# A change to a kernel

A Trainium2 kernel in raw Bass for eight cores. Each change is traced through the code before it is run; then its result is given, and at the end why.

## The inputs

From the reference program:

~~~python
D_MODEL = 1024
BATCH = 4
SEQ = 4096
DEPTH = 2
PLE_DIM = 256
POOL_WINDOWS = (2, 4, 8, 16)
N_POOL_GROUPS = 4
POOL_WIDTH = D_MODEL
POOL_GROUP_DIM = POOL_WIDTH // N_POOL_GROUPS
SGU_WIDTH = D_MODEL
SGU_CHUNK = 128
SGU_GROUPS = 8
SGU_GROUP_DIM = SGU_WIDTH // SGU_GROUPS
N_BRANCH = 2
IN_WIDTH = POOL_WIDTH + 2 * SGU_WIDTH + N_BRANCH * D_MODEL
D_FF = 4 * D_MODEL
EPS = 1e-6
kernel_name = "hybrid_pool_sgu_gated_block"
def setup_inputs(seed: int = 0) -> dict:
    key = jax.random.key(seed)
    ks = jax.random.split(key, 24)
    def nrm(k, shape, scale):
        return jax.random.normal(k, shape, jnp.float32) * scale
    def gain(k, shape):
        return 1.0 + 0.05 * jax.random.normal(k, shape, jnp.float32)
    L, D = DEPTH, D_MODEL
    return {
        "x": nrm(ks[0], (BATCH, SEQ, D), 1.0),
        "p": nrm(ks[1], (DEPTH, BATCH, SEQ, PLE_DIM), 1.0),
        "pre_mix_g": gain(ks[2], (L, D)),
        "w_in": nrm(ks[3], (L, D, IN_WIDTH), D ** -0.5),
        "b_in": nrm(ks[4], (L, IN_WIDTH), 0.02),
        "pool_w": nrm(ks[5], (L, N_POOL_GROUPS, POOL_GROUP_DIM, POOL_GROUP_DIM), POOL_GROUP_DIM ** -0.5),
        "pool_scale": gain(ks[6], (L, POOL_WIDTH)),
        "sgu_ln_g": gain(ks[7], (L, SGU_WIDTH)),
        "sgu_ln_b": nrm(ks[8], (L, SGU_WIDTH), 0.02),
        "sgu_w_s": nrm(ks[9], (L, SGU_GROUPS, SGU_CHUNK, SGU_CHUNK), SGU_CHUNK ** -0.5),
        "sgu_b_s": 1.0 + 0.1 * jax.random.normal(ks[10], (L, SGU_GROUPS, SGU_CHUNK), jnp.float32),
        "w_pa": nrm(ks[11], (L, POOL_WIDTH, D), POOL_WIDTH ** -0.5),
        "w_pb": nrm(ks[12], (L, SGU_WIDTH, D), SGU_WIDTH ** -0.5),
        "w_o": nrm(ks[13], (L, D, D), D ** -0.5),
        "post_mix_g": gain(ks[14], (L, D)),
        "pre_ffn_g": gain(ks[15], (L, D)),
        "w_ff1": nrm(ks[16], (L, D, D_FF), D ** -0.5),
        "w_ff2": nrm(ks[17], (L, D_FF, D), D_FF ** -0.5),
        "post_ffn_g": gain(ks[18], (L, D)),
        "w_ple_gate": nrm(ks[19], (L, D, D), D ** -0.5),
        "w_ple_proj": nrm(ks[20], (L, PLE_DIM, D), PLE_DIM ** -0.5),
        "post_ple_g": gain(ks[21], (L, D)),
    }
~~~

## The kernel

This version passes the check below. Parts that the changes do not touch are left out, as marked.

~~~python
import numpy as np
import concourse.bass as bass
import concourse.mybir as mybir
from contextlib import ExitStack
from concourse.bass_utils import run_bass_kernel_spmd
F32 = mybir.dt.float32
BF16 = mybir.dt.bfloat16
AF = mybir.ActivationFunctionType
ALU = mybir.AluOpType
D = 1024
L = 2
NCORES = 8
OWN = 2048
HALO = 128
NTOK = OWN + HALO
TT = 512
NTILE = 4
OWN0 = 32
COLS = OWN0 + TT
EPS = 1e-6
NBLK = 36
NCONST = L * 96 + 128 + 80
NWBUF = 4
BLK = 4096
SHORT_POOLW, SHORT_PROJ = 10, 34
V_PREMIX, V_POSTMIX, V_PREFFN, V_POSTFFN, V_POSTPLE, V_PSCALE, V_LNG, V_LNB = range(8)
POOL_WINDOWS = (2, 4, 8, 16)
SHORT_BLKS = (SHORT_POOLW, SHORT_PROJ)
SEM_NS = 90.0
TABLE_NS = 1300.0
HOLD_NS = 400.0
SWITCH_NS = 2500.0
ROUNDS = 8
NS_COL = 0.417
class Res:
    __slots__ = ("w", "rs", "const")
    def __init__(self, const=False):
        self.w = None
        self.rs = []
        self.const = const
class Op:
    __slots__ = ("i", "eng", "fns", "ns", "deps", "sem", "inc", "table", "nominal", "late", "tok", "users",
                 "left", "ready", "end", "due")
    def __init__(self, i, eng, fns, ns, deps, sem, inc, table, nominal, late):
        self.i, self.eng, self.fns, self.ns, self.deps = i, eng, fns, ns, deps
        self.sem, self.inc, self.table, self.nominal, self.late = sem, inc, table, nominal, late
        self.tok = None
        self.users = []
        self.left = 0
        self.ready = 0.0
        self.end = 0.0
        self.due = 0.0
class Prog:
    ENG = ("pe", "act", "dve", "pool", "sp")
    FREE = ("act", "dve")
    def __init__(self):
        self.ops = []
        self.semh = {}
        self.clock = 0.0
        self.spans = []
        self.q = {k: [] for k in self.ENG}
    def add_sem(self, key, handle):
        self.semh[key] = handle
    def _record(self, eng, fns, ns, reads, writes, sem, inc, table=None, late=0.0):
        deps = set()
        for r in reads:
# ... lines 67 to 83 left out
    def op(self, eng, ns, fn, reads=(), writes=(), table=None, late=0.0):
        return self._record(eng, [fn], ns, reads, writes, eng, 1, table, late)
    def group(self, fns, ns, reads=(), writes=()):
        return self._record("pe", fns, ns, reads, writes, "pe", 1)
    def dma(self, eng, sem, fn, ns, reads=(), writes=()):
        return self._record(eng, [fn], ns, reads, writes, sem, 16)
    def _links(self):
        for o in self.ops:
            o.users = []
        for o in self.ops:
            for d in o.deps:
                d.users.append(o)
# ... lines 96 to 187 left out
        def may(o):
            if o.table is None or o.table == table:
                return o.ready
            return max(o.ready, table_end + HOLD_NS)
# ... lines 192 to 248 left out
    def build(self, final_eng, final):
        order = self._schedule()
        cnt = {}
        for k in self.ENG:
            for o in order[k]:
                cnt[o.sem] = cnt.get(o.sem, 0) + o.inc
                o.tok = (o.sem, cnt[o.sem])
        for k in self.ENG:
            seen = {}
            q = self.q[k]
            for o in order[k]:
                self._waits(k, o.deps, seen, q)
                q.extend(o.fns[:-1])
                s = self.semh[o.sem]
                q.append(lambda e, fn=o.fns[-1], s=s, n=o.inc: fn(e).then_inc(s, n))
            if k == final_eng:
                self._waits(k, final, seen, q)
    def _waits(self, k, deps, seen, q):
        need = {}
        for d in deps:
            key, val = d.tok
            if key == "pe" and k == "pe":
                continue
            if seen.get(key, 0) >= val:
                continue
            if need.get(key, 0) < val:
                need[key] = val
        for key, val in need.items():
            seen[key] = val
            s = self.semh[key]
            q.append(lambda e, s=s, val=val: e.wait_ge(s, val))
def R(n, const=False):
    return [Res(const) for _ in range(n)]
def act_ns(n, psum, ptrs=0):
    return (136.0 if psum else 190.0) + 0.833 * n + 93.0 * ptrs
def dve_ns(n, psum, rate=1.0):
    return (115.0 if psum else 185.0) + 1.042 * n / rate
def build_nc():
    nc = bass.Bass("TRN2", target_bir_lowering=False)
    xT = nc.dram_tensor("xT", [128, 8, NTOK], F32, kind="ExternalInput").ap()
    pT = nc.dram_tensor("pT", [L, 128, 2, NTOK], F32, kind="ExternalInput").ap()
    wst = nc.dram_tensor("wst", [L, NBLK, 128, BLK], F32, kind="ExternalInput").ap()
    cpack_d = nc.dram_tensor("cpack", [128, NCONST], F32, kind="ExternalInput").ap()
    bvrow_d = nc.dram_tensor("bvrow", [2, L * 1024], F32, kind="ExternalInput").ap()
    wsT_d = nc.dram_tensor("wsT", [128, L * 1024], F32, kind="ExternalInput").ap()
    bsbc_d = nc.dram_tensor("bsbc", [128, L * 1024], F32, kind="ExternalInput").ap()
    outT = nc.dram_tensor("outT", [128, 8, OWN], F32, kind="ExternalOutput").ap()
    P = Prog()
    with ExitStack() as es:
        def sb(name, shape, dt):
            return es.enter_context(nc.sbuf_tensor(name, shape, dt))
        WB = sb("WB", [128, NWBUF, BLK], BF16)
        BF = sb("BF", [128, 1024], F32)
        WSB = sb("WSB", [128, 1024], BF16)
        VB2 = sb("VB2", [2, L * 1024], BF16)
        CPACK = sb("CPACK", [128, NCONST], F32)
        CV = CPACK[:, 0:L * 64]
        BIN = CPACK[:, L * 64:L * 96]
        CM = CPACK[:, L * 96:L * 96 + 128]
        PC = CPACK[:, L * 96 + 128:NCONST]
        ONEB = sb("ONEB", [128, 128], BF16)
        ONEF = sb("ONEF", [128, 128], F32)
        EPSC = sb("EPSC", [128, 1], F32)
        EPSD = sb("EPSD", [128, 1], F32)
        TMP = sb("TMP", [128, 3, 528], F32)
        S1 = sb("S1", [128, COLS], F32)
        S2 = sb("S2", [128, COLS], F32)
        ZH = sb("ZH", [128, L, 8, 16], F32)
        T16 = sb("T16", [128, 16], F32)
        ST = sb("ST", [128, 2, 2, 6], F32)
        MVA = sb("MVA", [128, 2, 5, 2], F32)
        RSTD = sb("RSTD", [128, 2, 5], F32)
        NMR = sb("NMR", [128, 2, 5], F32)
        PS = es.enter_context(nc.psum_tensor("PS", [128, 8, 512], F32))
        for key in Prog.ENG + ("cst", "bv", "ws", "bs", "xh", "f0", "f1", "f2", "f3") + tuple("w%d" % i for i in range(NWBUF)):
            P.add_sem(key, es.enter_context(nc.semaphore("s_" + key)))
        rW, rPS, rTMP, rST = R(NWBUF), R(8), R(3), R(2)
        rBF, rWSB, rVB2, rS1, rS2, rT16 = (Res() for _ in range(6))
        rZH = [R(8) for _ in range(L)]
        rC, rOne = Res(), Res()
        rRSTD, rNMR = Res(), Res()
        class Stream:
            def __init__(self, s):
                self.s = s
                n = "AB"[s]
                self.xoff = 16 if s == 0 else 32
                self.X = sb("X" + n, [128, 8, COLS - self.xoff], F32)
                self.rX = R(8)
                self.off, self.U, self.rU, self.cb = [], [], [], []
                for i in range(7):
                    off = (0 if i in (0, 6) else 16) if s == 0 else 32
                    self.off.append(off)
                    self.rU.append(R(8))
                    self.cb.append((COLS - off) * 2)
                both = sb("U56" + n, [128, 8 * (2 * COLS - self.off[5] - self.off[6])], BF16)
                w5 = 8 * (COLS - self.off[5])
                for i in range(7):
                    if i == 5:
                        self.U.append(both[:, 0:w5])
                    elif i == 6:
                        self.U.append(both[:, w5:w5 + 8 * (COLS - self.off[6])])
                    else:
                        self.U.append(sb("U%d%s" % (i, n), [128, 8 * (COLS - self.off[i])], BF16)[:, :])
                self.RB = sb("RB" + n, [128, COLS - self.xoff], F32)
                self.rRB = Res()
# ... lines 354 to 358 left out
                for key in ("x", "o", "p", "e0", "e1"):
                    P.add_sem(key + n, es.enter_context(nc.semaphore("s_" + key + n)))
            def u(self, i, c, a, b):
                w = COLS - self.off[i]
                o = self.off[i]
                return self.U[i][:, c * w + a - o: c * w + b - o]
            def rr(self, i, b0, b1):
                cb = self.cb[i]
                return self.rU[i][b0 // cb: (b1 - 1) // cb + 1]
            def flat(self, i, b0, n, dt=F32):
                ap = self.U[i][:, b0 // 2: b0 // 2 + n * (2 if dt == F32 else 1)]
                return ap.bitcast(F32) if dt == F32 else ap
            def f(self, units, c, a, b, nch=1):
                i = units[c // 4]
                w = COLS - self.off[i]
                ap = self.U[i][:, :].bitcast(F32).rearrange("p (c t) -> p c t", c=4)
                q = c % 4
                res = self.rU[i][2 * q: 2 * (q + nch)]
                o = self.off[i]
                if nch == 1:
                    return ap[:, q, a - o: b - o], res
                return ap[:, q:q + nch, a - o: b - o], res
            def x(self, c, a, b):
                return self.X[:, c, a - self.xoff: b - self.xoff]
            def rb(self, a, b):
                return self.RB[:, a - self.xoff: b - self.xoff]
        SA, SB = Stream(0), Stream(1)
# ... lines 386 to 388 left out
        STREAMS = (SA, SB)
        psn = [0]
        def banks(n):
            b = psn[0]
            if b + n > 8:
                b = 0
            psn[0] = (b + n) % 8
            return list(range(b, b + n))
        tmn = [0]
        def tmp():
            t = tmn[0]
            tmn[0] = (t + 1) % 3
            return t
        def blocks(a, b):
            n = b - a
            if n <= 512:
                return [(a, n)]
            h = n // 2
            return [(a, h), (a + h, h)]
        def ps(bks, cbl):
            w = cbl[0][1]
            if len(bks) == 1:
                return PS[:, bks[0], 0:w]
            return PS[:, bks[0]:bks[0] + 2, 0:w]
        def sv(ap, cbl):
            return ap if len(cbl) == 1 else ap.rearrange("p (b w) -> p b w", b=2)
        stream = [(l, j) for _ in range(NTILE // 2) for l in range(L) for j in range(NBLK)]
        wstate = {"issued": 0, "cons": 0}
        def w_issue(behind=()):
            i = wstate["issued"]
            if i >= len(stream):
                return
            l, j = stream[i]
            b = i % NWBUF
            n = 2048 if j in SHORT_BLKS else BLK
            P.dma("pool", "w%d" % b,
                  lambda e: e.dma_start(out=WB[:, b, 0:n], in_=wst[l, j, :, 0:n]), 1.6 * n, reads=list(behind), writes=[rW[b]])
            wstate["issued"] += 1
        def w_take(n):
            i = wstate["cons"]
            wstate["cons"] += n
            return [(i + j) % NWBUF for j in range(n)]
        def cv(l, vi, c):
            col = (l * 8 + vi) * 8 + c
            return CV[:, col:col + 1]
        P.dma("sp", "cst", lambda e: e.dma_start(out=CPACK[:], in_=cpack_d), 700.0, writes=[rC])
        P.op("dve", 100.0, lambda e: e.memset(ONEB[:], 1.0), writes=[rOne])
        P.op("dve", 100.0, lambda e: e.memset(ONEF[:], 1.0), writes=[rOne])
        P.op("dve", 100.0, lambda e: e.memset(EPSC[:], EPS), writes=[rOne])
        P.op("act", 200.0, lambda e: e.activation(out=EPSD[:], in_=EPSC[:], func=AF.Ln), reads=[rOne], writes=[Res()], table="ln")
        rC.const = rOne.const = True
        XH = SA.flat(5, 0, 1024).rearrange("p (c t) -> p c t", c=8)
        rXH = SA.rr(5, 0, 4096)
        HH = SA.flat(2, 4224, 1024, BF16).rearrange("p (c t) -> p c t", c=8)
        rHH = SA.rr(2, 4224, 6272)
        SQH = SA.flat(3, 2112, 1024, BF16).rearrange("p (c t) -> p c t", c=8)
        rSQH = SA.rr(3, 2112, 4160)
        RBH = SA.flat(3, 4224, 128)
        rRBH = SA.rr(3, 4224, 4736)
        NTH = SA.flat(1, 4224, 1024, BF16)
        rNTH = SA.rr(1, 4224, 6272)
        VTH = SA.flat(4, 4224, 1024)
        rVTH = SA.rr(4, 4224, 8320)
        def load_x(S, t):
            a = OWN0 if t else 16
            c0 = HALO + t * TT - (OWN0 - a)
            n = COLS - a
            P.dma("sp", "xA" if S.s == 0 else "xB", lambda e: e.dma_start(
                out=S.X[:, :, a - S.xoff: COLS - S.xoff], in_=xT[:, :, c0:c0 + n]), 12000.0, writes=S.rX)
        def load_first():
            for d in range(4):
                P.dma("sp", "f%d" % d, lambda e, d=d: e.dma_start(
                    out=SA.X[:, 2 * d:2 * d + 2, :], in_=xT[:, 2 * d:2 * d + 2, HALO - 16:HALO + TT]), 2000.0,
                    writes=SA.rX[2 * d:2 * d + 2])
            P.dma("sp", "xh", lambda e: e.dma_start(out=XH, in_=xT[:, :, 0:HALO]), 2000.0, writes=rXH)
            w_issue(SA.rX[4:6])
            load_x(SB, 1)
            for _ in range(NWBUF - 1):
                w_issue(rXH)
        def load_x_early(S, t):
            c0 = HALO + t * TT
            for h in range(2):
                i = 5 + h
                o = S.off[i]
                ap = S.U[i][:, :].bitcast(F32).rearrange("p (c t) -> p c t", c=4)
                P.dma("sp", "e%d" % h + "AB"[S.s], lambda e, h=h, ap=ap, o=o: e.dma_start(
                    out=ap[:, :, OWN0 - o: COLS - o], in_=xT[:, 4 * h:4 * h + 4, c0:c0 + TT]), 6000.0, writes=S.rU[i])
# ... lines 476 to 514 left out
        def tail_ones(sq, rsq, cbl):
            bks = banks(len(cbl))
            for dc in range(8):
                fns = [lambda e, bk=bk, dc=dc, c0=c0, w=w: e.matmul(
                    PS[:, bk, 0:w], ONEB[:], sq(dc, c0, c0 + w), start=(dc == 0), stop=(dc == 7))
                    for bk, (c0, w) in zip(bks, cbl)]
                P.group(fns, sum(w for _, w in cbl) * NS_COL, reads=[rOne] + rsq(dc), writes=[rPS[bk] for bk in bks])
            return bks
        def rsqrt_of(dst, rdst, bks, cbl):
            n = sum(w for _, w in cbl)
            P.op("act", act_ns(n, True, 1), lambda e: e.activation(
                out=sv(dst, cbl), in_=ps(bks, cbl), func=AF.Ln, bias=EPSC[:, 0:1], scale=1.0 / D),
                reads=[rPS[bk] for bk in bks] + [rOne], writes=[rdst], table="ln")
            P.op("act", act_ns(n, False), lambda e: e.activation(out=dst, in_=dst, func=AF.Exp, scale=-0.5),
                 reads=[rdst], writes=[rdst], table="ln")
        class Pass:
            def __init__(self, S, st, l):
                self.S, self.l = S, l
                self.t = 2 * st + S.s
                self.halo = self.t == 0
                self.zr = ((0 if l == 0 else 16) if self.halo else OWN0, COLS)
                self.r = (16 if (self.halo and l == 0) else OWN0, COLS)
                self.cbs = blocks(*self.r)
                self.zcbs = blocks(*self.zr)
                self.n = self.r[1] - self.r[0]
                self.early = st > 0 and l == 0
                self.last = l == L - 1
            def sq(self, dc, a, b):
                return self.S.u(1, dc, a, b)
            def rsq(self, dc):
                return [self.S.rU[1][dc]]
            def xin(self, dc, a, b):
                if self.early:
                    return self.S.f((5, 6), dc, a, b)
                return self.S.x(dc, a, b), [self.S.rX[dc]]
            def premix_squares(self):
                a, b = (16, COLS) if self.halo else (OWN0, COLS)
                for dc in range(8):
                    xi, rx = self.xin(dc, a, b)
                    P.op("act", act_ns(b - a, False), lambda e, dc=dc, xi=xi: e.activation(
                        out=self.sq(dc, a, b), in_=xi, func=AF.Square), reads=rx, writes=self.rsq(dc))
            def premix_norm(self):
                S, l = self.S, self.l
                a, b = (16, COLS) if self.halo else (OWN0, COLS)
                cbl = blocks(a, b)
                bks = tail_ones(self.sq, self.rsq, cbl)
                rsqrt_of(S.rb(a, b), S.rRB, bks, cbl)
                for dc in range(8):
                    xi, rx = self.xin(dc, a, b)
                    P.op("dve", dve_ns(b - a, False), lambda e, dc=dc, xi=xi: e.scalar_tensor_tensor(
                        out=S.u(0, dc, a, b), in0=xi, scalar=cv(l, V_PREMIX, dc), in1=S.rb(a, b),
                        op0=ALU.mult, op1=ALU.mult), reads=rx + [S.rRB, rC], writes=[S.rU[0][dc]])
            def halo_norm(self):
# ... lines 568 to 581 left out
                P.op("dve", dve_ns(128, False), lambda e: e.tensor_copy(out=h3[:, :, 0:16], in_=HH[:, :, 96:112]),
                     reads=rHH, writes=S.rU[0])
            def fm(self, b, rhs, rrhs, nk, evac, cbl=None, fis=range(4), kstride=512, kouter=False, perk=False,
                   after=None):
                cbl = cbl or self.cbs
                n = sum(w for _, w in cbl)
                fis = list(fis)
                def mm(bk, k, fi, c0, w):
                    return lambda e: e.matmul(PS[:, bk, 0:w], WB[:, b, k * kstride + fi * 128: k * kstride + (fi + 1) * 128],
                                              rhs(k, c0, c0 + w), start=(k == 0), stop=(k == nk - 1))
                if kouter:
                    per = 4 // len(cbl)
                    for s0 in range(0, len(fis), per):
                        sub = fis[s0:s0 + per]
                        bkm = {fi: banks(len(cbl)) for fi in sub}
                        allb = [rPS[bk] for fi in sub for bk in bkm[fi]]
                        for k in range(nk):
                            fns = [mm(bkm[fi][ci], k, fi, c0, w) for fi in sub for ci, (c0, w) in enumerate(cbl)]
                            P.group(fns, n * len(sub) * NS_COL, reads=[rW[b]] + rrhs(k), writes=allb)
                            if k % 2 and k < nk - 1:
                                yield
                        for fi in sub:
                            evac(fi, bkm[fi])
                        yield
                    return
                for idx, fi in enumerate(fis):
                    bks = banks(len(cbl))
                    wr = [rPS[bk] for bk in bks]
                    step = 1 if (perk and idx == 0) else 8
                    for k0 in range(0, nk, step):
                        ks = range(k0, k0 + step)
                        fns = [mm(bks[ci], k, fi, c0, w) for k in ks for ci, (c0, w) in enumerate(cbl)]
                        P.group(fns, n * step * NS_COL, reads=[rW[b]] + [r for k in ks for r in rrhs(k)], writes=wr)
                        if k0 + step < nk and (k0 + step) % 8 == 0:
                            yield
                    evac(fi, bks)
                    if after is not None:
                        after(fi)
                    yield
            def h(self, k, a, b):
                return self.S.u(0, k, a, b)
            def rh(self, k):
                return [self.S.rU[0][k]]
            def z_half(self, b, half):
                S = self.S
                def evac(fi, bks):
                    slot = S.zn % S.zslots
                    S.zn += 1
                    w = COLS - S.zoff
                    b0 = slot * w * 4
                    self.pool_chunk(half * 4 + fi, S.flat(6, b0, w), S.rr(6, b0, b0 + w * 4), bks)
                yield from self.fm(b, self.h, self.rh, 8, evac, cbl=self.zcbs)
                w_done(S)
# ... lines 635 to 675 left out
            def vt(self, c):
                S = self.S
                i, b0 = (5, c * 4096) if c < 2 else (6, (c - 2) * 4096)
                return S.flat(i, b0, 1024), S.rr(i, b0, b0 + 4096)
            def chunks(self):
                return ([-1] if (self.halo and self.l == 0) else []) + [0, 1, 2, 3]
            def v_stage(self, bs):
                S, l = self.S, self.l
                for c in self.chunks():
# ... lines 685 to 714 left out
            def v_normed(self):
                S = self.S
                for c in self.chunks():
                    if c < 0:
                        src, rs, dst, rd = VTH, rVTH, NTH, rNTH
                    else:
                        src, rs = self.vt(c)
                        dst, rd = S.flat(2, c * 2048, 1024, BF16), S.rr(2, c * 2048, c * 2048 + 2048)
                    P.op("act", act_ns(1024, False, 2), lambda e, c=c, src=src, dst=dst: e.activation(
                        out=dst, in_=src, func=AF.Identity, scale=S.RSTD[:, c + 1:c + 2], bias=S.NMR[:, c + 1:c + 2]),
                        reads=rs + [rRSTD, rNMR], writes=rd)
            def in_half(self, b, unit, func, table, bcol, half, after=None):
                S, l = self.S, self.l
                x0, x1 = self.r
                def evac(fi, bks):
                    fc = half * 4 + fi
                    col = l * 32 + bcol + fc
                    P.op("act", act_ns(self.n, True, 1), lambda e: e.activation(
                        out=sv(S.u(unit, fc, x0, x1), self.cbs), in_=ps(bks, self.cbs), func=func,
                        bias=BIN[:, col:col + 1]), reads=[rPS[bk] for bk in bks] + [rC], writes=[S.rU[unit][fc]],
                        table=table)
                yield from self.fm(b, self.h, self.rh, 8, evac, kouter=(unit == 3 and half == 0), after=after)
                w_done(S)
            def u_half(self, b, half):
                return self.in_half(b, 3, AF.Gelu_apprx_tanh, "gelu", 8, half)
            def ga_half(self, b, half):
                return self.in_half(b, 4, AF.Sigmoid, "sigmoid", 16, half)
            def gb_half(self, b, half):
                return self.in_half(b, 5, AF.Sigmoid, "sigmoid", 24, half,
                                    after=lambda fi: self.sgu_head(half * 4 + fi))
            def sgu_gate(self, h, src, rs, a, b):
                S, l = self.S, self.l
                tb = tmp()
                n = b - a
                bf = BF[:, h * 128:(h + 1) * 128]
                if n == 512:
                    out = TMP[:, tb, 0:n].rearrange("p (a t) -> p a t", a=4)
                    in0 = src.rearrange("p (a t) -> p a t", a=4)
                    in1 = bf.unsqueeze(1).broadcast_to([128, 4, 128])
                else:
                    out, in0, in1 = TMP[:, tb, 0:n], src, bf[:, 128 - n:128]
                P.op("dve", dve_ns(n, True), lambda e: e.scalar_tensor_tensor(
                    out=out, in0=in0, scalar=cv(l, V_LNG, h), in1=in1, op0=ALU.mult, op1=ALU.add),
                    reads=rs + [rC, rBF], writes=[rTMP[tb]])
                P.op("dve", dve_ns(n, False), lambda e: e.tensor_tensor(
                    out=S.u(3, h, a, b), in0=TMP[:, tb, 0:n], in1=S.u(3, h, a, b), op=ALU.mult),
                    reads=[rTMP[tb], S.rU[3][h]], writes=[S.rU[3][h]])
            def sgu_halo(self):
                bk = banks(1)[0]
                fns = [lambda e, h=h: e.matmul(
                    PS[:, bk, h * 16:(h + 1) * 16], NTH[:, h * 128:(h + 1) * 128],
                    WSB[:, h * 128 + 112:(h + 1) * 128], start=True, stop=True) for h in range(8)]
                P.group(fns, 600.0, reads=rNTH + [rWSB], writes=[rPS[bk]])
                for h in range(8):
                    self.sgu_gate(h, PS[:, bk, h * 16:(h + 1) * 16], [rPS[bk]], 16, 32)
            def sgu_head(self, h):
                S = self.S
                bk = banks(1)[0]
                fns = [lambda e, c=c: e.matmul(
                    PS[:, bk, c * 128:(c + 1) * 128], S.flat(2, c * 2048 + h * 256, 128, BF16),
                    WSB[:, h * 128:(h + 1) * 128], start=True, stop=True) for c in range(4)]
                P.group(fns, 512 * NS_COL, reads=S.rU[2] + [rWSB], writes=[rPS[bk]])
                self.sgu_gate(h, PS[:, bk, 0:512], [rPS[bk]], OWN0, COLS)
            def pm_stage(self, b4):
                S, l = self.S, self.l
                a, b = self.r
                for gi in range(8):
                    g, dh = gi // 2, gi % 2
                    bks = banks(len(self.cbs))
                    fns = []
                    for cc in range(2):
                        for bk, (c0, w) in zip(bks, self.cbs):
                            o0 = (g * 2 + cc) * 256 + dh * 128
                            fns.append(lambda e, bk=bk, o0=o0, g=g, cc=cc, c0=c0, w=w: e.matmul(
                                PS[:, bk, 0:w], WB[:, b4, o0:o0 + 128], S.u(1, 2 * g + cc, c0, c0 + w),
                                start=(cc == 0), stop=(cc == 1)))
                    P.group(fns, 2 * self.n * NS_COL, reads=[rW[b4], S.rU[1][2 * g], S.rU[1][2 * g + 1]],
                            writes=[rPS[bk] for bk in bks])
                    rp = [rPS[bk] for bk in bks]
                    out = sv(S.u(0, gi, a, b), self.cbs)
                    if gi % 2 == 0:
                        P.op("dve", dve_ns(self.n, True), lambda e, bks=bks, gi=gi, out=out: e.tensor_scalar(
                            out=out, in0=ps(bks, self.cbs), scalar1=cv(l, V_PSCALE, gi), scalar2=None, op0=ALU.mult),
                            reads=rp + [rC], writes=[S.rU[0][gi]])
                    else:
                        P.op("act", act_ns(self.n, True, 1), lambda e, bks=bks, gi=gi, out=out: e.activation(
                            out=out, in_=ps(bks, self.cbs), func=AF.Identity, scale=cv(l, V_PSCALE, gi)),
                            reads=rp + [rC], writes=[S.rU[0][gi]])
                    if gi % 4 == 3:
                        yield
                w_done(S)
            def pa_half(self, blk, half):
                S = self.S
                a, b = self.r
                def evac(fi, bks):
                    oc = half * 4 + fi
                    ga = sv(S.u(4, oc, a, b), self.cbs)
                    P.op("dve", dve_ns(self.n, True), lambda e: e.tensor_tensor(
                        out=ga, in0=ps(bks, self.cbs), in1=ga, op=ALU.mult),
                        reads=[rPS[bk] for bk in bks] + [S.rU[4][oc]], writes=[S.rU[4][oc]])
                yield from self.fm(blk, self.h, self.rh, 8, evac, perk=(half == 0))
                w_done(S)
            def pb_half(self, blk, half):
                S = self.S
                a, b = self.r
                def evac(fi, bks):
                    oc = half * 4 + fi
                    gb = S.u(5, oc, a, b)
                    P.op("dve", dve_ns(self.n, True), lambda e: e.tensor_tensor(
                        out=sv(gb, self.cbs), in0=ps(bks, self.cbs), in1=sv(gb, self.cbs), op=ALU.mult),
                        reads=[rPS[bk] for bk in bks] + [S.rU[5][oc]], writes=[S.rU[5][oc]])
                    P.op("dve", dve_ns(self.n, False, 2), lambda e: e.tensor_tensor(
                        out=gb, in0=gb, in1=S.u(4, oc, a, b), op=ALU.add),
                        reads=[S.rU[5][oc], S.rU[4][oc]], writes=[S.rU[5][oc]])
                yield from self.fm(blk, lambda k, c0, c1: S.u(3, k, c0, c1), lambda k: [S.rU[3][k]], 8, evac,
                                   perk=(half == 0))
                w_done(S)
            def evac_O(self, units, oc, bks, vi):
                S, l = self.S, self.l
                a, b = self.r
                rp = [rPS[bk] for bk in bks]
                o, ro = S.f(units, oc, a, b)
                P.op("act", act_ns(self.n, True), lambda e: e.activation(
                    out=sv(self.sq(oc, a, b), self.cbs), in_=ps(bks, self.cbs), func=AF.Square),
                    reads=rp, writes=self.rsq(oc) + rp)
                if oc % 2:
                    P.op("act", act_ns(self.n, True, 1), lambda e: e.activation(
                        out=sv(o, self.cbs), in_=ps(bks, self.cbs), func=AF.Identity, scale=cv(l, vi, oc)),
                        reads=rp + [rC], writes=ro)
                else:
                    P.op("dve", dve_ns(self.n, True), lambda e: e.tensor_scalar(
                        out=sv(o, self.cbs), in0=ps(bks, self.cbs), scalar1=cv(l, vi, oc), scalar2=None, op0=ALU.mult),
                        reads=rp + [rC], writes=ro)
            def o_half(self, blk, half):
                S = self.S
                yield from self.fm(blk, lambda k, c0, c1: S.u(5, k, c0, c1), lambda k: [S.rU[5][k]], 8,
                                   lambda fi, bks: self.evac_O((2, 3), half * 4 + fi, bks, V_POSTMIX),
                                   kouter=(half == 0))
                w_done(S)
            def norm(self):
                S = self.S
                a, b = self.r
                bks = tail_ones(self.sq, self.rsq, self.cbs)
                rsqrt_of(S.rb(a, b), S.rRB, bks, self.cbs)
            def residual(self, units, vi=None, hunit=None, hvi=None):
# ... lines 860 to 886 left out
            def post_mix(self):
                self.norm()
                self.residual((2, 3), hunit=0, hvi=V_PREFFN)
            def acts(self, k):
                return 2 + k // 8, k % 8
            def ff1_block(self, blk, j):
                S = self.S
                a, b = self.r
                def evac(fi, bks):
                    u, c = self.acts(j * 4 + fi)
                    tb = tmp()
                    t = TMP[:, tb, 0:self.n]
                    rp = [rPS[bk] for bk in bks]
                    P.op("act", act_ns(self.n, True), lambda e: e.activation(
                        out=sv(t, self.cbs), in_=ps(bks, self.cbs), func=AF.Relu), reads=rp, writes=[rTMP[tb]])
                    P.op("dve", dve_ns(self.n, True), lambda e: e.tensor_tensor(
                        out=sv(S.u(u, c, a, b), self.cbs), in0=ps(bks, self.cbs), in1=sv(t, self.cbs), op=ALU.mult),
                        reads=rp + [rTMP[tb]], writes=[S.rU[u][c]])
                yield from self.fm(blk, self.h, self.rh, 8, evac, kouter=(j == 0))
                w_done(S)
            def ffn_eps(self):
                S = self.S
                a, b = self.r
                for dc in range(8):
                    P.op("act", act_ns(self.n, False), lambda e, dc=dc: e.activation(
                        out=self.sq(dc, a, b), in_=S.x(dc, a, b), func=AF.Square), reads=[S.rX[dc]], writes=self.rsq(dc))
            def ffn_eps2(self):
                S = self.S
# ... lines 915 to 923 left out
            def ff2_block(self, blk, j):
                S = self.S
                def rhs(k, c0, c1):
                    u, c = self.acts(k)
                    return S.u(u, c, c0, c1)
                def rrhs(k):
                    u, c = self.acts(k)
                    return [S.rU[u][c]]
# ... lines 932 to 934 left out
            def post_ffn(self):
                S = self.S
# ... lines 937 to 946 left out
            def load_p(self):
                S = self.S
                a, b = self.r
                c0 = HALO + self.t * TT - (OWN0 - a)
                P.dma("pool", "pA" if S.s == 0 else "pB", lambda e: e.dma_start(
                    out=S.PB[:, :, 0:self.n], in_=pT[self.l, :, :, c0:c0 + self.n]), 1500.0, writes=[S.rPB])
            def ple_stage(self, bs):
                S = self.S
                a, b = self.r
                bp = bs[1]
                for half in range(2):
                    gate = {}
                    def evac(fi, bks, half=half, gate=gate):
                        tb = tmp()
                        gate[fi] = tb
                        t = TMP[:, tb, 0:self.n]
                        P.op("act", act_ns(self.n, True), lambda e: e.activation(
                            out=sv(t, self.cbs), in_=ps(bks, self.cbs), func=AF.Sigmoid),
                            reads=[rPS[bk] for bk in bks], writes=[rTMP[tb]], table="sigmoid")
# ... lines 966 to 982 left out
                    if half == 0:
                        yield from self.ple_first(bs[0], evac, after)
                        w_done(S)
                    else:
                        yield from self.fm(bs[2], lambda k, c0, c1: S.u(2, k, c0, c1), lambda k: [S.rU[2][k]], 8, evac,
                                           after=after)
                w_done(S, 2)
            def ple_first(self, blk, evac, after):
                S = self.S
                pend = []
                def ev(fi, bks):
                    pend.append((fi, bks))
                for _ in self.fm(blk, lambda k, c0, c1: S.u(2, k, c0, c1), lambda k: [S.rU[2][k]], 8, ev, kouter=True):
                    while pend:
                        fi, bks = pend.pop(0)
                        evac(fi, bks)
                        after(fi)
                    yield
            def post_ple(self):
                self.norm()
                self.residual((3, 4), vi=V_POSTPLE)
                if self.last:
                    S = self.S
                    t = self.t
                    for dc in range(8):
                        stores.append(P.dma("sp", "oA" if S.s == 0 else "oB", lambda e, dc=dc: e.dma_start(
                            out=outT[:, dc, t * TT:(t + 1) * TT], in_=S.x(dc, OWN0, COLS)), 1500.0, reads=[S.rX[dc]]))
        stores = []
        def w_done(S, n=1):
            if S.s == 1:
                for _ in range(n):
                    w_issue()
        def run(gens, inserts=()):
            ins = sorted(inserts, key=lambda x: x[0])
            i = 0
            for gen in gens:
                for _ in gen:
                    while ins and ins[0][0] <= i:
                        ins.pop(0)[1]()
                    i += 1
            for _, fn in ins:
                fn()
        def v_norm():
            P.op("act", 300.0, lambda e: e.activation(
                out=RSTD[:], in_=MVA[:, :, :, 1], func=AF.Ln, bias=EPSC[:, 0:1], scale=1.0),
                reads=SA.rMV + SB.rMV + [rOne], writes=[rRSTD], table="ln")
            P.op("act", 210.0, lambda e: e.activation(out=RSTD[:], in_=RSTD[:], func=AF.Exp, scale=-0.5),
                 reads=[rRSTD], writes=[rRSTD], table="ln")
            P.op("dve", 100.0, lambda e: e.scalar_tensor_tensor(
                out=NMR[:], in0=MVA[:, :, :, 0], scalar=-1.0, in1=RSTD[:], op0=ALU.mult, op1=ALU.mult),
                reads=SA.rMV + SB.rMV + [rRSTD], writes=[rNMR])
        P.op("dve", 60.0, lambda e: e.memset(MVA[:], 1.0), writes=SA.rMV + SB.rMV)
        load_first()
        first = Pass(SA, 0, 0)
        first.premix_squares()
        first.premix_norm()
        first.halo_norm()
        bias_setup()
        sgu_setup(0, SA, 2, 0)
        prev = None
        for st in range(NTILE // 2):
            for l in range(L):
                A, B = Pass(SA, st, l), Pass(SB, st, l)
                nxt = (st, 1) if l == 0 else ((st + 1, 0) if st + 1 < NTILE // 2 else None)
                def both(n, gens, ia=(), ib=()):
                    bs = w_take(n)
                    run(gens(A, bs), ia)
                    run(gens(B, bs), ib)
                ia = []
                if prev is not None:
                    ia.append((0, prev.post_ple))
                ia += [(4 if prev is None else 0, B.premix_squares), (6 if prev is None else 9, B.premix_norm),
                       (10, lambda: sgu_setup2(l))]
                both(3, lambda T, w: [T.u_half(w[0], 0), T.u_half(w[1], 1), T.z_half(w[2], 0)], ia)
                if prev is not None and prev.last:
                    load_x(SB, B.t)
                bs = w_take(3)
                run([A.v_stage(bs), A.ga_half(bs[2], 0)])
                run([B.v_stage(bs)])
                v_norm()
                A.v_normed()
                B.v_normed()
                run([B.ga_half(bs[2], 0)])
                if st == 0 and l == 0:
                    A.sgu_halo()
                both(3, lambda T, w: [T.z_half(w[0], 1), T.ga_half(w[1], 1), T.gb_half(w[2], 0)])
                both(3, lambda T, w: [T.gb_half(w[0], 1), T.pm_stage(w[1]), T.pa_half(w[2], 0)])
                both(2, lambda T, w: [T.pa_half(w[0], 1), T.pb_half(w[1], 0)])
                both(3, lambda T, w: [T.pb_half(w[0], 1), T.o_half(w[1], 0), T.o_half(w[2], 1)],
                     (), [(0, A.post_mix)])
                both(3, lambda T, w: [T.ff1_block(w[j], j) for j in range(3)],
                     [(0, B.post_mix), (4, A.ffn_eps), (11, A.ffn_eps2)], [(4, B.ffn_eps)])
                A.load_p()
                B.load_p()
                both(3, lambda T, w: [T.ff1_block(w[j], 3 + j) for j in range(3)], [(1, B.ffn_eps2)])
                both(2, lambda T, w: [T.ff1_block(w[j], 6 + j) for j in range(2)])
                both(2, lambda T, w: [T.ff2_block(w[j], j) for j in range(2)])
                both(3, lambda T, w: [T.ff2_block(w[j], 2 + j) for j in range(3)])
                both(3, lambda T, w: [T.ff2_block(w[j], 5 + j) for j in range(3)], (), [(0, A.post_ffn)])
                bs = w_take(3)
                if nxt is not None and A.last:
                    load_x_early(SA, 2 * nxt[0])
                run([A.ple_stage(bs)], [(0, B.post_ffn)])
                if nxt is not None:
                    sgu_setup(nxt[1], SA, 2, 0)
                if nxt is not None and B.last:
                    load_x_early(SB, 2 * nxt[0] + 1)
                ins = [(0, A.post_ple)]
                if nxt is not None:
                    NA = Pass(SA, *nxt)
                    ins += [(0, NA.premix_squares), (7, NA.premix_norm)]
                run([B.ple_stage(bs)], ins)
                if nxt is not None and A.last:
                    load_x(SA, 2 * nxt[0])
                prev = B
        prev.post_ple()
        P.build("sp", stores)
        with nc.Block() as block:
            @block.tensor
            def _(e):
                for f in P.q["pe"]:
                    f(e)
            @block.scalar
            def _(e):
                for f in P.q["act"]:
                    f(e)
            @block.vector
            def _(e):
                for f in P.q["dve"]:
                    f(e)
            @block.gpsimd
            def _(e):
                for f in P.q["pool"]:
                    f(e)
            @block.sync
            def _(e):
                for f in P.q["sp"]:
                    f(e)
    return nc
def _fm8(v):
    return np.ascontiguousarray(v.reshape(8, 128).T)
def _blk_k512(W, col0):
    K = W.shape[0]
    return W[:, col0:col0 + 512].reshape(K // 128, 128, 512).transpose(1, 0, 2).reshape(128, -1)
def _build_wstream(inp):
    ws = np.zeros((L, NBLK, 128, BLK), np.float32)
    for l in range(L):
        w_in = inp["w_in"][l]
        order = [1024, 1536, 0, 2048, 2560, 3072, 512, 3584, 4096, 4608]
        for j, c0 in enumerate(order):
            ws[l, j] = _blk_k512(w_in, c0)
        ws[l, SHORT_POOLW, :, :2048] = inp["pool_w"][l].reshape(4, 2, 128, 256).transpose(2, 0, 1, 3).reshape(128, 2048)
        for i, name in enumerate(("w_pa", "w_pb", "w_o")):
            for half in range(2):
                ws[l, 11 + 2 * i + half] = _blk_k512(inp[name][l], half * 512)
        for j in range(8):
            ws[l, 17 + j] = _blk_k512(inp["w_ff1"][l], j * 512)
        w2 = inp["w_ff2"][l]
        for j in range(8):
            ws[l, 25 + j] = w2[:, j * 128:(j + 1) * 128].reshape(32, 128, 128).transpose(1, 0, 2).reshape(128, BLK)
        for half in range(2):
            ws[l, 33 + 2 * half] = _blk_k512(inp["w_ple_gate"][l], half * 512)
        ws[l, SHORT_PROJ, :, :2048] = inp["w_ple_proj"][l].reshape(2, 128, 1024).transpose(1, 0, 2).reshape(128, 2048)
    return ws
_NC_CACHE = {}
def make_in_maps(inp):
    x, p = inp["x"], inp["p"]
    B, S, _ = x.shape
    wst = _build_wstream(inp)
    cvec = np.zeros((128, L * 64), np.float32)
    names = ["pre_mix_g", "post_mix_g", "pre_ffn_g", "post_ffn_g", "post_ple_g", "pool_scale", "sgu_ln_g", "sgu_ln_b"]
    for l in range(L):
        for vi, nm in enumerate(names):
            cvec[:, (l * 8 + vi) * 8:(l * 8 + vi + 1) * 8] = _fm8(inp[nm][l])
    binfm = np.zeros((128, L * 32), np.float32)
    bvrow = np.zeros((2, L * 1024), np.float32)
    for l in range(L):
        b = inp["b_in"][l]
        for gi, c0 in enumerate((0, 1024, 3072, 4096)):
            binfm[:, l * 32 + gi * 8: l * 32 + (gi + 1) * 8] = _fm8(b[c0:c0 + 1024])
        bvrow[:, l * 1024:(l + 1) * 1024] = b[2048:3072]
    wsT = np.ascontiguousarray(inp["sgu_w_s"].transpose(3, 0, 1, 2)).reshape(128, L * 1024)
    bsbc = np.ascontiguousarray(np.broadcast_to(inp["sgu_b_s"].reshape(1, L * 1024), (128, L * 1024)))
    si = np.arange(128)
    cmask = (si[:, None] <= si[None, :]).astype(np.float32)
    in_maps = []
    for c in range(NCORES):
        b, half = c // 2, c % 2
# ... lines 1171 to 1190 left out
def kernel(**inputs):
    inp = {k: np.asarray(v, dtype=np.float32) for k, v in inputs.items()}
    B, S, _ = inp["x"].shape
# ... lines 1194 to 1200 left out
        b, half = c // 2, c % 2
# ... lines 1202 to 1205 left out
~~~

## The check

Each version is built for the chip and then run in the instruction-level simulator with its race detector on. The run must end, and the outputs must be finite and agree with the reference within bounds. A version can fail by a data race, a semaphore race, a deadlock, NaN or inf, wrong values, a read of memory that it has not written, or a refusal by the build. The simulator fills memory that was never written with NaN and refuses most reads of bytes that still belong to an earlier tile. The race detector takes semaphore waits and drains, with what follows from them, as order. Queue order serves between TensorE's matmuls and transposes, except in the row-tile case below; on another engine it does not order a compute instruction's write after an earlier compute instruction's read, whatever the distance. It also counts as data races, when nothing orders them, two engines on one PSUM bank and 32-partition quadrant, reads included; two matmuls from different row tiles of one tiling mode into one bank and quadrant; and two Pool instructions in which different Q7 cores both read or both write the same 16 partitions, the cores being counted from each operand's start partition. A wait on an engine's compute instruction covers its earlier compute instructions. Most reads of SBUF or PSUM bytes last written under another tensor's name are refused, padding included.

## Change 1, to the kernel above

~~~diff
--- before.py
+++ after.py
@@ -293,6 +293,7 @@
     wsT_d = nc.dram_tensor("wsT", [128, L * 1024], F32, kind="ExternalInput").ap()
     bsbc_d = nc.dram_tensor("bsbc", [128, L * 1024], F32, kind="ExternalInput").ap()
     outT = nc.dram_tensor("outT", [128, 8, OWN], F32, kind="ExternalOutput").ap()
+    wfold = nc.dram_tensor("wfold", [L, 2, 128, BLK], BF16, kind="Internal").ap()
     P = Prog()
     with ExitStack() as es:
         def sb(name, shape, dt):
@@ -320,7 +321,7 @@
         RSTD = sb("RSTD", [128, 2, 5], F32)
         NMR = sb("NMR", [128, 2, 5], F32)
         PS = es.enter_context(nc.psum_tensor("PS", [128, 8, 512], F32))
-        for key in Prog.ENG + ("cst", "bv", "ws", "bs", "xh", "f0", "f1", "f2", "f3") + tuple("w%d" % i for i in range(NWBUF)):
+        for key in Prog.ENG + ("cst", "fo", "bv", "ws", "bs", "xh", "f0", "f1", "f2", "f3") + tuple("w%d" % i for i in range(NWBUF)):
             P.add_sem(key, es.enter_context(nc.semaphore("s_" + key)))
         rW, rPS, rTMP, rST = R(NWBUF), R(8), R(3), R(2)
         rBF, rWSB, rVB2, rS1, rS2, rT16 = (Res() for _ in range(6))
@@ -412,15 +413,24 @@
             return PS[:, bks[0]:bks[0] + 2, 0:w]
         def sv(ap, cbl):
             return ap if len(cbl) == 1 else ap.rearrange("p (b w) -> p b w", b=2)
-        stream = [(l, j) for _ in range(NTILE // 2) for l in range(L) for j in range(NBLK)]
+        stream = [(st, l, j) for st in range(NTILE // 2) for l in range(L) for j in range(NBLK)
+                  if st == 0 or j != SHORT_POOLW]
+        rFD = [R(2) for _ in range(L)]
+        rFB = [R(4), R(4)]
         wstate = {"issued": 0, "cons": 0}
         def w_issue(behind=()):
             i = wstate["issued"]
             if i >= len(stream):
                 return
-            l, j = stream[i]
+            st, l, j = stream[i]
             b = i % NWBUF
             n = 2048 if j in SHORT_BLKS else BLK
+            if st > 0 and j in (SHORT_POOLW + 1, SHORT_POOLW + 2):
+                h = j - SHORT_POOLW - 1
+                P.dma("pool", "w%d" % b, lambda e: e.dma_start(out=WB[:, b, :], in_=wfold[l, h]), 0.9 * n,
+                      reads=list(behind) + [rFD[l][h]], writes=[rW[b]])
+                wstate["issued"] += 1
+                return
             P.dma("pool", "w%d" % b,
                   lambda e: e.dma_start(out=WB[:, b, 0:n], in_=wst[l, j, :, 0:n]), 1.6 * n, reads=list(behind), writes=[rW[b]])
             wstate["issued"] += 1
@@ -775,34 +785,6 @@
                     WSB[:, h * 128:(h + 1) * 128], start=True, stop=True) for c in range(4)]
                 P.group(fns, 512 * NS_COL, reads=S.rU[2] + [rWSB], writes=[rPS[bk]])
                 self.sgu_gate(h, PS[:, bk, 0:512], [rPS[bk]], OWN0, COLS)
-            def pm_stage(self, b4):
-                S, l = self.S, self.l
-                a, b = self.r
-                for gi in range(8):
-                    g, dh = gi // 2, gi % 2
-                    bks = banks(len(self.cbs))
-                    fns = []
-                    for cc in range(2):
-                        for bk, (c0, w) in zip(bks, self.cbs):
-                            o0 = (g * 2 + cc) * 256 + dh * 128
-                            fns.append(lambda e, bk=bk, o0=o0, g=g, cc=cc, c0=c0, w=w: e.matmul(
-                                PS[:, bk, 0:w], WB[:, b4, o0:o0 + 128], S.u(1, 2 * g + cc, c0, c0 + w),
-                                start=(cc == 0), stop=(cc == 1)))
-                    P.group(fns, 2 * self.n * NS_COL, reads=[rW[b4], S.rU[1][2 * g], S.rU[1][2 * g + 1]],
-                            writes=[rPS[bk] for bk in bks])
-                    rp = [rPS[bk] for bk in bks]
-                    out = sv(S.u(0, gi, a, b), self.cbs)
-                    if gi % 2 == 0:
-                        P.op("dve", dve_ns(self.n, True), lambda e, bks=bks, gi=gi, out=out: e.tensor_scalar(
-                            out=out, in0=ps(bks, self.cbs), scalar1=cv(l, V_PSCALE, gi), scalar2=None, op0=ALU.mult),
-                            reads=rp + [rC], writes=[S.rU[0][gi]])
-                    else:
-                        P.op("act", act_ns(self.n, True, 1), lambda e, bks=bks, gi=gi, out=out: e.activation(
-                            out=out, in_=ps(bks, self.cbs), func=AF.Identity, scale=cv(l, V_PSCALE, gi)),
-                            reads=rp + [rC], writes=[S.rU[0][gi]])
-                    if gi % 4 == 3:
-                        yield
-                w_done(S)
             def pa_half(self, blk, half):
                 S = self.S
                 a, b = self.r
@@ -812,7 +794,8 @@
                     P.op("dve", dve_ns(self.n, True), lambda e: e.tensor_tensor(
                         out=ga, in0=ps(bks, self.cbs), in1=ga, op=ALU.mult),
                         reads=[rPS[bk] for bk in bks] + [S.rU[4][oc]], writes=[S.rU[4][oc]])
-                yield from self.fm(blk, self.h, self.rh, 8, evac, perk=(half == 0))
+                yield from self.fm(blk, lambda k, c0, c1: S.u(1, k, c0, c1),
+                                   lambda k: [S.rU[1][k], rFB[half][k // 2]], 8, evac, perk=(half == 0))
                 w_done(S)
             def pb_half(self, blk, half):
                 S = self.S
@@ -1022,6 +1005,33 @@
                     i += 1
             for _, fn in ins:
                 fn()
+        def fold(l, bp, bs):
+            for i in range(8):
+                w = WB[:, bp, i * 256:(i + 1) * 256]
+                P.op("dve", dve_ns(256, False, 2), lambda e, w=w, i=i: e.tensor_scalar(
+                    out=w, in0=w, scalar1=cv(l, V_PSCALE, i), scalar2=None, op0=ALU.mult),
+                    reads=[rW[bp], rC], writes=[rW[bp]])
+            for half in range(2):
+                b = bs[half]
+                for g in range(4):
+                    bk = banks(2) if psn[0] < 7 else banks(2)
+                    for cc in range(2):
+                        fns = [lambda e, dc=dc, cc=cc, g=g, b=b, bk=bk: e.matmul(
+                            PS[:, bk[cc], :], WB[:, bp, (g * 2 + dc) * 256 + cc * 128:(g * 2 + dc) * 256 + cc * 128 + 128],
+                            WB[:, b, (g * 2 + dc) * 512:(g * 2 + dc + 1) * 512], start=(dc == 0), stop=(dc == 1))
+                            for dc in range(2)]
+                        P.group(fns, 2 * 512 * NS_COL, reads=[rW[bp], rW[b], rFB[half][g]], writes=[rPS[bk[cc]]])
+                    for cc in range(2):
+                        k = g * 2 + cc
+                        out = WB[:, b, k * 512:(k + 1) * 512]
+                        if cc:
+                            P.op("act", act_ns(512, True), lambda e, out=out, bk=bk: e.activation(
+                                out=out, in_=PS[:, bk[1], :], func=AF.Copy), reads=[rPS[bk[1]]], writes=[rFB[half][g]])
+                        else:
+                            P.op("dve", dve_ns(512, True), lambda e, out=out, bk=bk: e.tensor_copy(
+                                out=out, in_=PS[:, bk[0], :]), reads=[rPS[bk[0]]], writes=[rFB[half][g]])
+                P.dma("sp", "fo", lambda e, half=half, b=b: e.dma_start(out=wfold[l, half], in_=WB[:, b, :]), 4000.0,
+                      reads=rFB[half] + [rW[b]], writes=[rFD[l][half]])
         def v_norm():
             P.op("act", 300.0, lambda e: e.activation(
                 out=RSTD[:], in_=MVA[:, :, :, 1], func=AF.Ln, bias=EPSC[:, 0:1], scale=1.0),
@@ -1066,8 +1076,21 @@
                 if st == 0 and l == 0:
                     A.sgu_halo()
                 both(3, lambda T, w: [T.z_half(w[0], 1), T.ga_half(w[1], 1), T.gb_half(w[2], 0)])
-                both(3, lambda T, w: [T.gb_half(w[0], 1), T.pm_stage(w[1]), T.pa_half(w[2], 0)])
-                both(2, lambda T, w: [T.pa_half(w[0], 1), T.pb_half(w[1], 0)])
+                if st == 0:
+                    bs = w_take(4)
+                    run([A.gb_half(bs[0], 1)])
+                    fold(l, bs[1], bs[2:])
+                    w_done(B.S)
+                    run([B.gb_half(bs[0], 1)])
+                    bs = bs[2:]
+                else:
+                    bs = w_take(1)
+                    run([A.gb_half(bs[0], 1)])
+                    run([B.gb_half(bs[0], 1)])
+                    bs = w_take(2)
+                run([A.pa_half(bs[0], 0), A.pa_half(bs[1], 1)])
+                run([B.pa_half(bs[0], 0), B.pa_half(bs[1], 1)])
+                both(1, lambda T, w: [T.pb_half(w[0], 0)])
                 both(3, lambda T, w: [T.pb_half(w[0], 1), T.o_half(w[1], 0), T.o_half(w[2], 1)],
                      (), [(0, A.post_mix)])
                 both(3, lambda T, w: [T.ff1_block(w[j], j) for j in range(3)],
@@ -1131,7 +1154,7 @@
         order = [1024, 1536, 0, 2048, 2560, 3072, 512, 3584, 4096, 4608]
         for j, c0 in enumerate(order):
             ws[l, j] = _blk_k512(w_in, c0)
-        ws[l, SHORT_POOLW, :, :2048] = inp["pool_w"][l].reshape(4, 2, 128, 256).transpose(2, 0, 1, 3).reshape(128, 2048)
+        ws[l, SHORT_POOLW, :, :2048] = inp["pool_w"][l].transpose(0, 2, 1).reshape(4, 2, 128, 256).transpose(2, 0, 1, 3).reshape(128, 2048)
         for i, name in enumerate(("w_pa", "w_pb", "w_o")):
             for half in range(2):
                 ws[l, 11 + 2 * i + half] = _blk_k512(inp[name][l], half * 512)
~~~

### Trace

1. Hunks in order.
 - An Internal DRAM tensor `wfold` [2, 2, 128, 4096] BF16 is added.
 - One semaphore, `fo`, is added.
 - `stream` becomes triples (st, l, j) and skips j = 10 for st > 0. `rFD` (DRAM halves) and `rFB` (4 pieces per half) appear, and `w_issue` loads j = 11, 12 from `wfold` when st > 0.
 - `pm_stage` is removed.
 - `pa_half` reads unit 1 instead of unit 0, plus `rFB`.
 - `fold` is added. It scales the pool block in place in WB, multiplies it into the two w_pa blocks through PSUM bank pairs, writes the product over WB, and stores it from SP on `fo`.
 - The main loop gets a fold branch for st = 0 and a short branch for st = 1.
 - The host transposes each `pool_w` group.

2. Does the algebra hold? The host block puts e (the pool output index) on partitions and d in the 256 columns at (g*2+dc)*256. `fold` scales column group i by `cv(l, V_PSCALE, i)`, with i = g*2+dc, whose partition is that same e. The matmul takes lhsT [e, 128 d's] and rhs w_pa rows (g*2+dc)*512, summed over dc = 0, 1. The output rows are d-chunk cc of group g, stored at k = g*2+cc. `pa_half` multiplies by `S.u(1, k, ...)`, the pooled chunk. The formula is right.

3. Are the operands legal? Each matmul output is 512 fp32, one bank. DVE and ACT read PSUM and write bf16 into SBUF. The load from `wfold` moves BF16 to BF16 from Pool, and the store goes from SP without a cast. `banks(2) if psn[0] < 7 else banks(2)` has two equal arms; from 7, `banks` itself wraps to 0. No refusal shows here.

4. Can the in-place write beat a reader? For g = 0 both matmul groups read `rFB[half][0]` and are recorded before the two evacuations, which write that resource. The DVE write of k = 0 and ACT write of k = 1 therefore follow both matmul groups, and the `rPS` reads order data and banks. `pa_half` lists `rFB[half][k // 2]`, so it follows the evacuations. The code of `_record` is left out, but the reads and writes lists that it receives name each of these accesses.

5. Which slots are in use at st = 0, l = 0? `load_first` issues i = 0..3. B's completions before the changed lines are 3 for u, u, z; then v_stage plus ga; then 3 for z, ga, gb. The `w_done` of v_stage is in left-out lines. The layer consumes 36 blocks, and the visible B completions of the passing version total 34, ple_stage giving 1 + 2, so v_stage must supply 2 if the ring is to stay level. That makes nine completions, so issued = 13 (i = 0..12) and cons = 9. `w_take(4)` returns (9, 10, 11, 12) % 4 = slots 1, 2, 3, 0: gb, pool, pa half 0, pa half 1. All four are loaded.

6. Does the new completion free the right slot? The order is `run([A.gb_half(bs[0], 1)])`, `fold(...)`, `w_done(B.S)`, `run([B.gb_half(bs[0], 1)])`. The `w_done(B.S)` means to give back the pool slot 2, but `w_issue` takes `b = i % NWBUF` with i = 13, which is slot 1. Slot 1 still holds block 9, which B has not read. The DMA writes `rW[1]`, ordered after A's matmuls; then `B.gb_half` reads `rW[1]` and is ordered after that DMA.

7. What does B then multiply? Stream index 13 is j = 13, the first half of w_pb. B's gate-b columns 512 to 1023 at st = 0 are made from w_pb rather than w_in. The bytes are written and the accesses ordered, so no data race or NaN follows; the values are finite and wrong on every schedule. At l = 1, i = 36 + 9 = 45 is again slot 1, with 49 issued into slot 1 too early. This is a certain wrong result, if the run reaches the comparison.

8. Could the shared `fo` semaphore stop the run sooner? `fold` stores half 0 and half 1 with `P.dma("sp", "fo", ...)`. For l = 0 their tokens are (fo, 16) and (fo, 32). The second store has reads `rFB[1] + [rW[0]]` and writes `rFD[0][1]`; none of these refers to the first store, so SP issues it without waiting for the first to finish.

9. Does anyone wait for 16 alone? The first store reads `rW[3]`. The next write of slot 3 is i = 15, in Pool's queue, recorded after i = 14 on slot 2. Its `rW[3]` dependencies include the first store and B's pa matmuls, so `_waits` emits `wait_ge(fo, 16)` on Pool. Then i = 16, slot 0, waits for fo >= 32. `FREE` names only act and dve for free ordering, and the scheduler itself is left out, so nothing printed reverses the two issues. No transitive route hides the 16: pa matmuls wait on evacuations, not on the store.

10. Can different increments meet that wait? Both stores are on SP's queue, and the Trainium skill's DMA page states that completion is not FIFO per issuing engine, and that two DMAs in flight sharing one semaphore let the later one's early engine completions fill the earlier one's count. Nothing makes the second store's increment come after Pool's wait, nor after the first store's completion. Thus fo can reach 16 through parts of store 1 while store 0 still reads slot 3 and Pool's i = 15 load overwrites it.

11. Is there an order through other engines? Pool's wait for B's pa half 0 matmuls sits next to the fo wait. Those matmuls follow fold's matmuls on PE, yet neither covers completion of an SP DMA. The printed code elsewhere uses `f0` to `f3`, and `e0` beside `e1`, for loads in flight together. The `oA` stores share one semaphore, but the next load into X names all of `S.rX`, whose highest count covers all eight. The `fo` wait at 16 covers only one of two. This is a race of the semaphore, independent of the values in step 7.

12. The rest briefly. For st = 1 the stream has 35 blocks a layer, and `w_take(1)`, `w_take(2)`, then 1 for pb match the skipped block. Each `wfold` load reads `rFD[l][h]`, so it waits on fo as well; all bytes of `wfold[l, h]` were stored from the full slot. Unit 1 columns are the ones that the removed stage read, so no new unwritten columns appear.

13. Weighing. Two faults stand: the slot taken from B too early, which gives wrong values on every schedule but shows only when outputs are compared; and the wait on fo >= 16 with two unordered 16-increments, which the race detector meets during the run, at the first layer's slot-3 refill. The second is met first, provided the detector holds two stores of one queue to be unordered. The forecast is a semaphore race, with wrong values as the next likeliest result.

Verdict before the run: it fails with a semaphore race (chance of passing: 3 in 100).

### Result

The version failed with a semaphore race.

~~~text
SemaphoreRace: Pool (I-18691) waits for semaphore $106 s_fo >= 16, which can be met by SP (I-19101) (incremented it to 16) and also by SP (I-19104) (incremented it to 32): on hardware the wait may pass after either.
~~~

## Trying a fix

Steps 8 to 10: `s_fo >= 16` on Pool (I-18691) is met by SP I-19101, reaching 16, or I-19104, reaching 32, the two `fold` stores. Each half needs its own semaphore. Step 6's early `w_done(B.S)` must also follow `B.gb_half`, whose completion refills slot 1.

~~~diff
--- before.py
+++ after.py
@@ -322,5 +322,5 @@
         NMR = sb("NMR", [128, 2, 5], F32)
         PS = es.enter_context(nc.psum_tensor("PS", [128, 8, 512], F32))
-        for key in Prog.ENG + ("cst", "fo", "bv", "ws", "bs", "xh", "f0", "f1", "f2", "f3") + tuple("w%d" % i for i in range(NWBUF)):
+        for key in Prog.ENG + ("cst", "fo0", "fo1", "bv", "ws", "bs", "xh", "f0", "f1", "f2", "f3") + tuple("w%d" % i for i in range(NWBUF)):
             P.add_sem(key, es.enter_context(nc.semaphore("s_" + key)))
         rW, rPS, rTMP, rST = R(NWBUF), R(8), R(3), R(2)
@@ -1031,5 +1031,5 @@
                             P.op("dve", dve_ns(512, True), lambda e, out=out, bk=bk: e.tensor_copy(
                                 out=out, in_=PS[:, bk[0], :]), reads=[rPS[bk[0]]], writes=[rFB[half][g]])
-                P.dma("sp", "fo", lambda e, half=half, b=b: e.dma_start(out=wfold[l, half], in_=WB[:, b, :]), 4000.0,
+                P.dma("sp", "fo%d" % half, lambda e, half=half, b=b: e.dma_start(out=wfold[l, half], in_=WB[:, b, :]), 4000.0,
                       reads=rFB[half] + [rW[b]], writes=[rFD[l][half]])
         def v_norm():
@@ -1081,6 +1081,6 @@
                     run([A.gb_half(bs[0], 1)])
                     fold(l, bs[1], bs[2:])
+                    run([B.gb_half(bs[0], 1)])
                     w_done(B.S)
-                    run([B.gb_half(bs[0], 1)])
                     bs = bs[2:]
                 else:
~~~

Each `fo` semaphore now has one store per layer. Layer 1's store follows the refilled slot and the evacuations that waited for layer 0's 16, so its increment comes after those waits. The later `w_done` gives i = 13 to slot 1 after B's read, then i = 14 to slot 2. One more semaphore is used. Left-out scheduling lines and the bf16 rounding of the folded weights remain as risks, both small beside the faults closed. Chance of passing: 86 in 100.

The patched version passed the check.

The run confirms that the patched version passes the check, though it was not run on a chip. The patch cures the race; moving `w_done(B.S)` was not tested alone. In the forecast, "gives i = 13 to slot 1" belongs to `B.gb_half`'s own completion; the moved call issues i = 14. These indices, and the evacuations' waits, rest on left-out lines.

## Why change 1 failed

The deciding rule is on the DMA page of the Trainium skill: completion is not FIFO per issuing engine, and with two DMAs in flight on one semaphore the later can fill the earlier one's count. Before the change nothing was stored from `WB`, and each slot's loads had a semaphore of their own. A chip could be harmed too: the page reports stale data seen on trn2 from this sharing. That loss in this kernel is not run.

The trace in hindsight. Steps 8 to 10 decided it. Step 5 is false in "the visible B completions of the passing version total 34": the end of `ff2_block` is left out, so 26 are visible, and 34 needs a guess of one for each of its eight blocks. The two completions in `v_stage` are likewise inferred from left-out lines, so the 13 issued in step 5, and with it the block that the early `w_done(B.S)` loads in steps 6 and 7, rest on that; the slots taken follow from the printed `w_take` calls alone. Step 12 is likely false in "so it waits on fo as well": with Pool's queue in recorded order, the refills at indices 51 and 52 have likely already waited for 48 and 64, so `_waits` skips the `fo` wait for the `wfold` loads; the order holds through those earlier waits. The second fault, the early `w_done(B.S)`, is not what the message reports, and no run compared outputs with it in place, so its wrong values are not shown; in the patched version `B.gb_half` runs before `w_done(B.S)`. The result settles the proviso in step 13: the detector holds the two stores unordered.

To carry over. When a change adds DMAs that share a semaphore, look for a wait on a count below the total where a later DMA's increment is ordered neither after that wait nor after the increments that the wait counts. Where slots are handed out in ring order, check also that an early release gives back the oldest slot only after its last reader.
